# A change to a kernel

A Trainium2 kernel in Tile. Each change is traced through the code before it is run; then its result is given, and at the end why.

## The inputs

From the reference program:

~~~python
D_MODEL = 1024
BATCH = 1
SEQ = 2048
DEPTH = 2
CTX_LEN = 256
GRID_W = 64
EPS = 1e-6
F32 = jnp.float32
CONV_WIDTH = 512
SSM_WIDTH = 512
SSM_GROUP = 16
SSM_GROUPS = SSM_WIDTH // SSM_GROUP
SSM_STATE = 64
DT_MIN = 1e-3
DT_MAX = 1e-1
EVEN_IN = 4 * CONV_WIDTH + 2 * SSM_WIDTH
EVEN_MIX = CONV_WIDTH + SSM_WIDTH
MLA_HEADS = 16
QK_NOPE = 64
QK_ROPE = 32
QK_DIM = QK_NOPE + QK_ROPE
V_HEAD = 64
Q_LORA = 384
KV_LORA = 256
MLA_MIX = MLA_HEADS * V_HEAD
ODD_IN = Q_LORA + KV_LORA + QK_ROPE + MLA_MIX
ROPE_BASE = 10000.0
Q_BLOCK = 128
N_EVEN = (DEPTH + 1) // 2
N_ODD = DEPTH // 2
kernel_name = 'hybrid_conv_s5_mla_prefix_dit'
~~~

The reference program's inputs, by name, type and shape:

~~~text
x: float32 [1, 2048, 1024]
c: float32 [1, 1024]
ctx: float32 [1, 256, 1024]
c_ctx: float32 [1024]
mod_w: float32 [2, 1024, 3072]
mod_b: float32 [2, 3072]
norm_w: float32 [2, 1024]
e_w_in: float32 [1, 1024, 3072]
e_conv_w: float32 [1, 3, 512]
e_lam_re: float32 [1, 2, 32, 64]
e_lam_im: float32 [1, 2, 32, 64]
e_log_step: float32 [1, 2, 32]
e_b_re: float32 [1, 2, 32, 64, 16]
e_b_im: float32 [1, 2, 32, 64, 16]
e_c_re: float32 [1, 2, 32, 16, 64]
e_c_im: float32 [1, 2, 32, 16, 64]
e_d: float32 [1, 512]
e_glu_w: float32 [1, 512, 512]
e_glu_b: float32 [1, 512]
e_w_out: float32 [1, 1024, 1024]
o_w_in: float32 [1, 1024, 1696]
o_q_a_norm: float32 [1, 384]
o_w_uq: float32 [1, 384, 1536]
o_kv_a_norm: float32 [1, 256]
o_w_ukv: float32 [1, 256, 2048]
o_q_norm: float32 [1, 96]
o_k_norm: float32 [1, 96]
o_w_out: float32 [1, 1024, 1024]
~~~

## The kernel

This version passes the check below. Parts that the changes do not touch are left out, as marked.

~~~python
import math
from contextlib import ExitStack
import numpy as np
import concourse.bass as bass
import concourse.tile as tile
from concourse import mybir
from concourse.masks import make_identity
F32 = mybir.dt.float32
F32R = mybir.dt.float32r
F16 = mybir.dt.float16
I32 = mybir.dt.int32
AF = mybir.ActivationFunctionType
ALU = mybir.AluOpType
AX = mybir.AxisListType
PSUM = bass.MemoryType.PSUM
DRAM = bass.MemoryType.DRAM
P = 128
D = 1024
KD = D // P
NT = 2048
NCTX = 256
T = 8
CC = NCTX // T
NCH = (NCTX + NT) // T
# ... lines 25 to 28 left out
NH = 16
NOPE = 64
ROPE = 32
QD = 96
VH = 64
# ... lines 34 to 36 left out
PSH = 15.0 * math.log(2.0)
# ... lines 38 to 42 left out
LAGS = (12, 13, 15, 16)
# ... lines 44 to 49 left out
def hybrid_conv_s5_mla_kernel(tc, x, c, ctx, c_ctx, mod_w, mod_b, norm_w, e_w_in, e_conv_w, e_lam_re, e_lam_im,
# ... lines 51 to 55 left out
    V, S, GP, PE, SP = nc.vector, nc.scalar, nc.gpsimd, nc.tensor, nc.sync
    xl = x[0].rearrange("(b p j) d -> b p j d", p=P, j=T)
    xc = ctx[0].rearrange("(k j) d -> j k d", j=T)
    ol = out[0].rearrange("(b p j) d -> b p j d", p=P, j=T)
    with ExitStack() as top:
# ... lines 61 to 74 left out
        hd = dt("hd", [NH, P, D])
# ... lines 76 to 81 left out
        gd = dt("gd", [16, P, D])
# ... lines 83 to 86 left out
        def dma(out, in_, eng=None):
            (eng or SP).dma_start(out=plain(out), in_=plain(in_))
# ... lines 89 to 116 left out
        def rsqrt(pool, v, shape, tag, bufs=2):
# ... lines 118 to 127 left out
        dma(out=rows[0:8], in_=c[0].rearrange("(k p) -> k p", p=P))
        dma(out=rows[8:16], in_=c_ctx.rearrange("(k p) -> k p", p=P))
# ... lines 130 to 140 left out
        dma(out=rows[16:32], in_=mod_b[0, 0:2 * D].rearrange("(k p) -> k p", p=P))
        dma(out=rows[32:40], in_=norm_w[0].rearrange("(k p) -> k p", p=P))
# ... lines 143 to 159 left out
        def mods(L, blocks, mp, psp, tag, ahead, space):
            chunks = [(cb, k) for cb in blocks for k in range(KD)]
            tiles = []
# ... lines 163 to 170 left out
            for x_, (cb, k) in enumerate(chunks):
                load()
                mw = tiles[x_]
                if k == 0:
                    mb = mp.tile([1, 512], F32, name="mb")
# ... lines 176 to 187 left out
                if cb < 2 * D:
                    tp = psp.tile([P, 512], F32, name="psm", tag=tag)
                    PE.transpose(tp[:, 0:P], mrow, idf)
                    k0 = cb % D // P
# ... lines 192 to 211 left out
        with ExitStack() as l0:
# ... lines 213 to 215 left out
            turn_p = psum.enter_context(tc.tile_pool(name="turn", bufs=3, space=PSUM))
            mod_p = psum.enter_context(tc.tile_pool(name="mod", bufs=2, space=PSUM))
            acc_p = psum.enter_context(tc.tile_pool(name="acc0", bufs=3, space=PSUM))
            def turn():
                return turn_p.tile([P, 512], F32, name="turn", tag="turn")
# ... lines 221 to 419 left out
            def s5_prep(pp):
# ... lines 421 to 432 left out
                PW = pp.tile([P, 2, 2 * T + 1, G], F32, name="PW", bufs=1)
                with tc.tile_pool(name="pt", bufs=1, side="right") as pt:
# ... lines 435 to 455 left out
                for i in range(2):
                    pv = PW[:, i].rearrange("p k g -> p g k")
# ... lines 458 to 478 left out
                GB = 4
# ... lines 480 to 483 left out
                for g0 in range(0, G, GB):
                    gs = slice(g0, g0 + GB)
# ... lines 486 to 590 left out
            mp = mps.enter_context(tc.tile_pool(name="mp", bufs=2))
# ... lines 592 to 608 left out
            def m_col(n):
# ... lines 610 to 612 left out
                k0 = 2 * n
# ... lines 614 to 670 left out
            tp = turn()
            PE.transpose(tp[:, :NROW], rows, idf[:NROW, :NROW])
            V.tensor_copy(out=cols[:, 40:], in_=tp[:, 40:NROW])
            tp = turn()
# ... lines 675 to 711 left out
            def prep_all():
                with tc.tile_pool(name="pp", bufs=2, side="right") as pp:
                    yield from s5_prep(pp)
                with tc.tile_pool(name="pk", bufs=2, side="right") as pp:
# ... lines 716 to 769 left out
            def s5_quarter(q, qp):
# ... lines 771 to 788 left out
                for g in range(QS):
                    if g + 1 < QS:
                        xm[g + 1] = load(g + 1, xmd[g0 + g + 1].rearrange("p e i n -> p (e i) n"), "xmq", 4)
                    x_ = xm.pop(g)
# ... lines 793 to 798 left out
                    S.copy(out=St[0:64, :, g, 1:], in_=ps[0:64, :, 0:NC2])
                    S.copy(out=St[64:P, :, g, 1:C2 + 1], in_=ps[64:P, :, C2 - 1::-1])
                    S.copy(out=St[64:P, :, g, C2 + 1:], in_=ps[64:P, :, NC2 - 1:C2 - 1:-1])
                yield
                Sb = St[:, :, :, 1:].rearrange("p a g (b s) -> p a g b s", s=NS)
                def step(o, s, k, n):
                    sh = [P, 2, QS, n]
                    ar = AR[:, :, k, gsl, None].to_broadcast(sh)
                    ai = AI[:, :, k, gsl, None].to_broadcast(sh)
# ... lines 808 to 826 left out
                for g in range(QS):
                    e_ = GP if g in (0, 3, 5) else V
                    nm = "f" if e_ is V else "h"
                    ar = AR[:, :, None, 0:NS - 1, g0 + g].to_broadcast(sh)
                    ai = AI[:, :, None, 0:NS - 1, g0 + g].to_broadcast(sh)
                    E = Sb[:, :, g, 0:NB - 1, NS - 1:NS].to_broadcast(sh)
                    Er = Sb[:, ::-1, g, 0:NB - 1, NS - 1:NS].to_broadcast(sh)
# ... lines 834 to 841 left out
                for h_ in range(2):
                    R = qp.tile([P, 2, 4, NC2], F32, name="R", bufs=1)
                    h4 = slice(4 * h_, 4 * h_ + 4)
                    S.copy(out=R[0:64], in_=St[0:64, :, h4, 0:NC2])
                    S.copy(out=R[64:P, :, :, 0:C2], in_=St[64:P, :, h4, C2 - 1::-1])
                    yield
                    S.copy(out=R[64:P, :, :, C2:], in_=St[64:P, :, h4, NC2 - 1:C2 - 1:-1])
                    yield
                    yield
                    for gg in range(4):
# ... lines 852 to 854 left out
                        km, wm = mats.pop(g)
# ... lines 856 to 896 left out
            def glu_prep():
                gl = gls.enter_context(tc.tile_pool(name="glu1", bufs=1, side="right"))
# ... lines 899 to 921 left out
            mp1 = mps.enter_context(tc.tile_pool(name="mp1", bufs=2, side="right"))
            ms = mods_side(mp1)
# ... lines 924 to 929 left out
            for n in range(24):
                for k, _ in enumerate(in_product(n, 1, aT, wp)):
# ... lines 932 to 940 left out
                    if step % 5 in (0, 2, 3) and next(ms, "end") == "end" and not gens and gp is None:
# ... lines 942 to 944 left out
                    if gp is not None:
# ... lines 946 to 958 left out
            wt = pa.enter_context(tc.tile_pool(name="wA", bufs=1))
# ... lines 960 to 965 left out
            def a_load(kt):
                lt = kt - 2
# ... lines 968 to 973 left out
                else:
                    j, b = lt // 2, lt % 2
# ... lines 976 to 982 left out
            tiles = list(range(2, 18)) + [0, 1]
            with tc.tile_pool(name="glu", bufs=2, side="right") as gl:
# ... lines 985 to 998 left out
                for j in range(T):
# ... lines 1000 to 1004 left out
                    mx = mxs[j] = gl.tile([P, 4, NCH], F32, name="gm", bufs=3)
                    for n in range(4):
# ... lines 1007 to 1010 left out
                        S.activation(out=mx[:, n, :], in_=ps[:, :NCH], func=AF.Sigmoid, bias=glub[:, n:n + 1])
# ... lines 1012 to 1017 left out
                    if j == 5:
                        a_load(tiles[0])
# ... lines 1020 to 1029 left out
        with pa:
            acc_p = pa.enter_context(tc.tile_pool(name="accA", bufs=6, space=PSUM))
            tp_p = pa.enter_context(tc.tile_pool(name="tpA", bufs=2, space=PSUM))
            wk = pa.enter_context(tc.tile_pool(name="wkA", bufs=2))
            rowA = {}
            def gate_row(cnd):
                rowA[cnd] = wk.tile([P, D], F32, name="rowA", bufs=1)
# ... lines 1037 to 1041 left out
            NKV = NH * (NOPE + VH)
# ... lines 1043 to 1048 left out
            def at_tile(kt):
                a = big.tile([P, 2, KD, P], F32R, name="at", bufs=2)
# ... lines 1051 to 1059 left out
            def kv_prep(n):
                ns = slice(n * 512, (n + 1) * 512)
                w = s_tile([P, D]).rearrange("p (k h a n) -> p k h a n", k=2, a=2, n=VH)
                sq2 = s_tile([P, D])
                sq = sq2[:, 0:512].rearrange("p (k h n) -> p k h n", k=2, n=VH)
                dma(out=w.rearrange("p k h a n -> p k (h a n)"), in_=o_w_ukv[0][:, ns].rearrange("(k p) n -> p k n", p=P))
# ... lines 1066 to 1082 left out
                for k in range(2):
                    V.tensor_tensor(out=w[:, k, :, 1, :], in0=w[:, k, :, 1, :],
                                    in1=vsc.rearrange("p (h n) -> p h n", n=VH), op=ALU.mult)
                dma(out=kvd[:, :, ns].rearrange("k p n -> p k n"), in_=w.rearrange("p k h a n -> p k (h a n)"))
# ... lines 1087 to 1090 left out
            def a_out(kt):
                st = stA[kt]
                h = wk.tile([P, D], F32, name="hA")
# ... lines 1094 to 1096 left out
                for n in range(2):
                    ps = acc_p.tile([P, 512], F32, name="accA", tag="acc")
                    ns = slice(n * 512, (n + 1) * 512)
                    for k in range(KD):
                        mm3(ps, st["mh"][:, k, :], st["ml"][:, k, :], woh[:, k, ns], wol[:, k, ns], k == 0, k == KD - 1)
                    V.tensor_tensor(out=h[:, ns], in0=ps, in1=g_bc[:, ns], op=ALU.mult)
                GP.tensor_tensor(out=h, in0=h, in1=st["xt"], op=ALU.add)
                st["h"] = h
            def a_norm(kt):
                st = stA[kt]
                h = st["h"]
                ss = wk.tile([P, 1], F32, name="ssA")
                S.activation(out=st["xt"], in_=h, func=AF.Square, accum_out=ss)
                V.tensor_scalar(out=ss, in0=ss, scalar1=1.0 / D, scalar2=EPS, op0=ALU.mult, op1=ALU.add)
                r = rsqrt(wk, ss, [P, 1], "rA")
                an = wk.tile([P, D], F32, name="anA", bufs=1)
                V.tensor_scalar(out=an, in0=h, scalar1=r, scalar2=None, op0=ALU.mult)
                if kt >= 2:
                    dma(out=hd[kt - 2], in_=h)
                st["an"] = an
            def a_tr(kt):
                an = stA.pop(kt)["an"]
                cnd = 1 if kt < 2 else 0
                at = at_tile(kt)
                for k in range(0, KD, 4):
# ... lines 1122 to 1124 left out
                    pv = ps.rearrange("p (k n) -> p k n", k=4)
                    a = wk.tile([P, 4, P], F32, name="ea")
                    for kk in range(k, k + 4):
                        S.activation(out=a[:, kk - k], in_=pv[:, kk - k], func=AF.Identity,
                                     scale=scc[:, 1, cnd, kk:kk + 1], bias=shc[:, 1, cnd, kk:kk + 1])
                    split(at[:, 0, k:k + 4], at[:, 1, k:k + 4], a, V, GP if k else V)
                if kt >= 2:
                    dma(out=a1d[kt], in_=at)
            for n in range(19):
                if n < 17:
                    a_load(tiles[n + 1])
                if n < 18:
                    a_out(tiles[n])
                if 2 <= n < 10:
                    wi_prep(n - 2)
                elif 10 <= n < 14:
# ... lines 1141 to 1145 left out
                if n > 0:
                    a_tr(tiles[n - 1])
                if n < 18:
                    a_norm(tiles[n])
            dump("h", hd)
# ... lines 1151 to 1170 left out
        with ExitStack() as pb:
# ... lines 1172 to 1174 left out
            wt = pb.enter_context(tc.tile_pool(name="wB", bufs=1))
# ... lines 1176 to 1187 left out
            wk = pb.enter_context(tc.tile_pool(name="wkB", bufs=2))
# ... lines 1189 to 1198 left out
            def prep_uq():
                for k in range(3):
                    c_ = cols[:, 56 + k:57 + k]
                    for h_ in range(2):
# ... lines 1203 to 1205 left out
                        S.activation(out=uqh[:, k, s_], in_=w, func=AF.Copy, scale=c_)
                        V.scalar_tensor_tensor(out=uql[:, k, s_], in0=w, scalar=c_, in1=uqh[:, k, s_].bitcast(F32),
                                               op0=ALU.mult, op1=ALU.subtract)
            def b_load(kt):
                if kt > 2:
                    dma(out=at_tile(kt), in_=a1d[kt])
                stB[kt] = dict(at=ats[kt])
                if kt >= 2:
                    stB[kt]["rt"] = wk.tile([P, 2, 2, ROPE // 2], F32, name="rtA", bufs=3)
                    dma(out=stB[kt]["rt"], in_=rope_tab[kt - 2])
            def b_in(kt):
                st = stB[kt]
                at = st["at"]
                lat = kt >= 2
                ss3 = wk.tile([P, 3], F32, name="ss3")
                jk = wk.tile([P, QL], F32, name="jkA", bufs=1)
                pk = accB()[:, 0:KVL + ROPE]
                for k in range(KD):
                    mm3(pk, at[0][:, k], at[1][:, k], wi_k(0, k), wi_k(1, k), k == 0, k == KD - 1)
                S.activation(out=jk[:, :KVL], in_=pk[:, :KVL], func=AF.Square, accum_out=ss3[:, 1:2])
                S.activation(out=jk[:, :ROPE], in_=pk[:, KVL:], func=AF.Square, accum_out=ss3[:, 2:3])
                if lat:
                    pq = accB()[:, 0:QL]
                    for k in range(KD):
                        mm3(pq, at[0][:, k], at[1][:, k], wi_q(0, k), wi_q(1, k), k == 0, k == KD - 1)
# ... lines 1231 to 1235 left out
            def b_r3(kt):
# ... lines 1237 to 1239 left out
                stB[kt]["r3"] = yield from rsqrt_steps(wk, ss3, [P, 3], "r3", 2)
            def b_cn(kt):
                st = stB[kt]
                r3, pk = st["r3"], st["pk"]
                cn = wk.tile([P, NL], F32, name="cnA")
                S.activation(out=cn[:, QL:QL + KVL], in_=pk[:, :KVL], func=AF.Copy, scale=r3[:, 1:2])
# ... lines 1246 to 1248 left out
                if kt >= 2:
                    S.activation(out=cn[:, 0:QL], in_=st["pq"], func=AF.Copy, scale=r3[:, 0:1])
                    rt = st["rt"]
                    ro = wk.tile([P, 2, 2, ROPE // 2], F32, name="roA")
# ... lines 1253 to 1257 left out
                    rq = wk.tile([P, 2, 2, ROPE // 2], F32, name="rqB")
# ... lines 1259 to 1262 left out
            def b_tr(kt):
# ... lines 1264 to 1270 left out
                ck = wk.tile([P, 2, 2, P], F32R, name="ckA")
                pv = ps[:, 0:2 * P].rearrange("p (k n) -> p k n", k=2)
                S.copy(out=ck[:, 0], in_=pv)
                V.tensor_tensor(out=ck[:, 1], in0=pv, in1=ck[:, 0].bitcast(F32), op=ALU.subtract)
                krt = wk.tile([ROPE, 2, P], F32R, name="krtA")
                S.copy(out=krt[:, 0], in_=ps[0:ROPE, 2 * P:3 * P])
                V.tensor_tensor(out=krt[:, 1], in0=ps[0:ROPE, 2 * P:3 * P], in1=krt[:, 0].bitcast(F32), op=ALU.subtract)
                dma(out=krd[:, :, kt * P:(kt + 1) * P].rearrange("a r n -> r a n"), in_=krt)
                st["ck"] = ck
                if kt >= 2:
# ... lines 1281 to 1283 left out
                    cq = wk.tile([P, 2, 3, P], F32R, name="cqA", bufs=1)
                    pv = ps[:, 0:3 * P].rearrange("p (k n) -> p k n", k=3)
                    S.copy(out=cq[:, 0], in_=pv)
                    V.tensor_tensor(out=cq[:, 1], in0=pv, in1=cq[:, 0].bitcast(F32), op=ALU.subtract)
                    st["cq"] = cq
            def b_up(kt):
# ... lines 1290 to 1293 left out
                vt = vtp.tile([P, 18, 2 * VH + 1], F16, name="Vy", bufs=2)[:, 0:NH]
                GP.memset(vt[:, :, VH:VH + 1], 1.0)
                ns_ = 3 if lat else 1
                ssq = wk.tile([P, ns_, NH], F32, name="ssq%d" % ns_)
                for n in range(4):
                    ps = accB()
                    ns = slice(n * 512, (n + 1) * 512)
                    for k in range(2):
                        mm3(ps, ck[:, 0, k], ck[:, 1, k], kvh[:, k, ns], kvl[:, k, ns], k == 0, k == 1)
                    pv = ps.rearrange("p (h n) -> p h n", n=NOPE + VH)
                    hs = slice(4 * n, 4 * n + 4)
                    S.copy(out=kk_[:, hs, :], in_=pv[:, :, 0:NOPE])
                    S.copy(out=vt[:, hs, 0:VH], in_=pv[:, :, NOPE:])
                    V.tensor_tensor(out=vt[:, hs, VH + 1:], in0=pv[:, :, NOPE:], in1=vt[:, hs, 0:VH], op=ALU.subtract)
                    if n % 2:
                        sq = wk.tile([P, NH // 2, QD], F32, name="sqB", tag="sqB", bufs=1)[:, :, 0:NOPE]
# ... lines 1310 to 1315 left out
                def k_scale():
                    V.tensor_scalar(out=ssq, in0=ssq, scalar1=1.0 / NOPE, scalar2=EPS, op0=ALU.mult, op1=ALU.add)
                    r = yield from rsqrt_steps(wk, ssq.rearrange("p a h -> p (a h)"), [P, ns_ * NH], "rB%d" % ns_, 2)
                    (V if kt == 17 else GP).tensor_tensor(out=kk_, in0=kk_, in1=r[:, 0:NH, None].to_broadcast([P, NH, NOPE]),
# ... lines 1320 to 1326 left out
                qk = wk.tile([P, NH, QD], F32, name="qsb", bufs=1)
                for n in range(4):
                    ps = accB()[:, 0:384]
                    ns = slice(n * 384, (n + 1) * 384)
                    for k in range(3):
                        mm3(ps, cq[:, 0, k], cq[:, 1, k], uqh[:, k, ns], uql[:, k, ns], k == 0, k == 2)
                    S.copy(out=qk[:, 4 * n:4 * n + 4, :], in_=ps.rearrange("p (h n) -> p h n", n=QD))
                    if n % 2:
                        sq = wk.tile([P, NH // 2, QD], F32, name="sqB", tag="sqB", bufs=1)
# ... lines 1336 to 1343 left out
                GP.tensor_tensor(out=qn, in0=qk[:, :, 0:NOPE],
                                 in1=r[:, NH:2 * NH, None].to_broadcast([P, NH, NOPE]), op=ALU.mult)
# ... lines 1346 to 1350 left out
                er.tensor_tensor(out=qrv, in0=qk[:, :, NOPE:QD], in1=r[:, 2 * NH:, None].to_broadcast([P, NH, ROPE]),
                                 op=ALU.mult)
                sh_ = [P, NH, 2, ROPE // 2]
                er.tensor_tensor(out=qa, in0=qr[:, :, ::-1, :], in1=rq[:, 1][:, None].to_broadcast(sh_), op=ALU.mult)
                er.tensor_tensor(out=qr, in0=qr, in1=rq[:, 0][:, None].to_broadcast(sh_), op=ALU.mult)
                er.tensor_tensor(out=qr, in0=qr, in1=qa, op=ALU.add)
                st["qn"], st["qr"] = qn, qrv
            def evacT(src, wcol):
# ... lines 1359 to 1361 left out
                pv = ps.rearrange("p (k n) -> p k n", k=4)
# ... lines 1363 to 1365 left out
                if kind == "w":
                    t = wk.tile([P, 1024], F32R, name="tT")
# ... lines 1368 to 1370 left out
                if wcol is None:
                    S.copy(out=t[:, 0], in_=pv)
                    V.tensor_tensor(out=t[:, 1], in0=pv, in1=t[:, 0].bitcast(F32), op=ALU.subtract)
                else:
                    S.activation(out=t[:, 0], in_=pv, func=AF.Copy, scale=wcol)
                    V.scalar_tensor_tensor(out=t[:, 1], in0=pv, scalar=wcol, in1=t[:, 0].bitcast(F32),
                                           op0=ALU.mult, op1=ALU.subtract)
                return t
            def b_heads(kt):
                st = stB.pop(kt)
                lt = kt - 2
                ks = slice(kt * P, (kt + 1) * P)
                ls_ = slice(lt * P, (lt + 1) * P)
# ... lines 1384 to 1437 left out
            def first_gates():
                ws = []
                for s in range(4):
                    ws.append(wk.tile([P, 512], F32, name="wg"))
# ... lines 1442 to 1473 left out
        with ExitStack() as at_:
            s_p = at_.enter_context(tc.tile_pool(name="s_p", bufs=2, space=PSUM))
            t_p = at_.enter_context(tc.tile_pool(name="t_p", bufs=1, space=PSUM))
            o_p = at_.enter_context(tc.tile_pool(name="o_p", bufs=1, space=PSUM))
            f_p = at_.enter_context(tc.tile_pool(name="f_p", bufs=2, space=PSUM))
            wt = at_.enter_context(tc.tile_pool(name="wC", bufs=1))
            wk = at_.enter_context(tc.tile_pool(name="wkC", bufs=2))
# ... lines 1481 to 1485 left out
                    return wt.tile([P, 2, 512], F32, name="S", bufs=SBUFS - 4)
# ... lines 1487 to 1490 left out
            VW = 2 * VH + 1
            pshift = PSH / scale
            NP = 9
            DS, DE, DL, DP = LAGS
# ... lines 1495 to 1497 left out
            ready = {(qb, h // 2): NP * (i + 1) + DP + 3 for i, (_, h, qb) in enumerate(its)}
            NI = len(its)
            total = NI * NP
            half_t = total // 2
            agenda = {}
            state = {}
            now = [0]
            def later(n, phase, fn):
                agenda.setdefault((now[0] + n, phase), []).append(fn)
            def phase(name):
                for fn in agenda.pop((now[0], name), []):
# ... lines 1509 to 1514 stand in the diff
                    dma(out=w, in_=src)
                    raw.append((w, s, n, scaled))
            raw = []
            def w_split():
                w, s, n, scaled = raw.pop(0)
                def hi():
                    if scaled is None:
                        S.copy(out=wfs(0, s), in_=w)
                    else:
                        S.activation(out=wfs(0, s), in_=w, func=AF.Copy, scale=invc[:, scaled:scaled + 1])
                def lo():
                    if scaled is None:
                        GP.tensor_tensor(out=wfs(1, s), in0=w, in1=wfs(0, s).bitcast(F32), op=ALU.subtract)
                    else:
                        V.scalar_tensor_tensor(out=wfs(1, s), in0=w, scalar=invc[:, scaled:scaled + 1],
                                               in1=wfs(0, s).bitcast(F32), op0=ALU.mult, op1=ALU.subtract)
                if scaled is not None:
                    GP.tensor_tensor(out=w, in0=w, in1=g1[:, n], op=ALU.mult)
                later(1, "pre", hi)
                later(1, "post", lo)
# ... lines 1535 to 1537 left out
            def products(slots, jobs, ahead, first=0):
# ... lines 1539 to 1545 left out
                tiles = {}
                def fetch(m):
                    if m < len(jobs):
                        tiles[m] = jobs[m][0]()
                for m, (_, mats, evac, need) in enumerate(jobs):
                    if m not in tiles:
                        while need and need not in turned:
                            yield from idle(1)
                        fetch(m)
                        yield from idle(2)
# ... lines 1556 to 1578 stand in the diff
                    dma(out=a, in_=a1d[lt + 2])
# ... lines 1580 to 1589 stand in the diff
                j, b = lt // 2, lt % 2
                def load():
                    a = big.tile([P, 2, KD, P], F32R, name="at", bufs=2)
                    ht = (wt.tile([P, 512], F32, name="raw", bufs=4) if k1 == 6 else wk.tile([P, 512], F32, name="fo"))
                    dma(out=a[:, :, k0:k1], in_=atd[lt, :, :, k0:k1])
# ... lines 1595 to 1611 stand in the diff
                        dma(out=a[:, :kn * P], in_=ad[lt, :, cs])
                        dma(out=gt[:, :kn * P], in_=gd[lt, :, cs])
                        def gated(a=a, gt=gt, kn=kn):
# ... lines 1615 to 1621 stand in the diff
                            pv = ps[:, :kn * P].rearrange("p (k n) -> p k n", k=kn)
# ... lines 1623 to 1633 stand in the diff
            def gslots(n):
                return [(k, o_w_in[0][k * P:(k + 1) * P, NL + n * 512:NL + n * 512 + 512], n, None) for k in range(KD)]
            def kslots(k0):
                return [(4 * n + k - k0, wo[k * P:(k + 1) * P, n * 512:(n + 1) * 512], n, k)
                        for n in range(2) for k in range(k0, k0 + 4)]
            def out_jobs(l0_, l1_, k0, k1):
                return [out_job(lt, n, k0, k1) for lt in range(l0_, l1_) for n in range(2)]
            def side():
                yield from products(gslots(0), [gate_job(lt, 0) for lt in range(16)], gslots(1), first=4)
                yield from products(gslots(1), [gate_job(lt, 1) for lt in range(16)], kslots(0))
# ... lines 1644 to 1649 left out
            def load_v(i):
                g, h, _ = its[i]
                vt_[g, h] = vtp.tile([P, 18, 2 * VH + 1], F16, name="Vy", bufs=2)
# ... lines 1653 to 1657 left out
            def scores(i, p):
                g, h, qb = its[i]
                st = state.setdefault(i, {})
                q = qt[i]
                ps = s_p.tile([P, 2, 512], F32, name="s", tag="s")
                for a in range(2):
                    c_ = 2 * p + a
                    K = kt_[g, h][c_ // KP]
                    cs = slice(c_ % KP * P, (c_ % KP + 1) * P)
                    mm3(ps[:, a], K[:, 0, cs], K[:, 1, cs], q[:, 0], q[:, 1], True, True)
                st["ps", p] = ps
# ... lines 1669 to 1688 stand in the diff
            def max_r(i):
# ... lines 1690 to 1721 stand in the diff
                e = V if i == NI - 1 and p % 2 else GP
                e.tensor_tensor(out=st["pl", p], in0=st["S", p], in1=st["ph", p], op=ALU.subtract)
            def pv(i, p):
                st = state[i]
                g, h, qb = its[i]
                Vt = vt_[g, h]
                if p == 0:
                    st["O"] = o_p.tile([P, 512], F32, name="O", tag="O")
                ph, pl, O = st["ph", p], st["pl", p], st["O"]
                def part(r_, n):
                    return O[:, r_ * VW:r_ * VW + n]
                for a in range(2):
                    c_ = 2 * p + a
                    v_ = Vt[:, c_]
                    todo = [(pl, r_, v_[:, 0:VH + 1]) for r_ in range(4)]
                    todo += [(ph, 3, v_[:, 0:VH + 1]), (ph, 3, v_[:, VH + 1:])] + [(ph, r_, v_) for r_ in range(3)]
# ... lines 1738 to 1740 left out
            def finish(i):
                g, h, qb = its[i]
                O = state.pop(i)["O"]
                rl = wk.tile([P, 4, 1], F32, name="rl")
                V.reciprocal(out=rl[:, :, 0], in_=O[:, VH::VW])
                if h % 2 == 0:
                    apair[qb] = wk.tile([P, 4, 2, VH], F32, name="A%d" % (qb % 2), bufs=1)
# ... lines 1748 to 1756 stand in the diff
                    c0 = (h // 2) * P
                    later(1, "post", lambda: dma(out=ad[4 * qb:4 * qb + 4, :, c0:c0 + P].rearrange("t p n -> p t n"),
                                                 in_=ap_.rearrange("p t a n -> p t (a n)")))
            def tail(qb, t0, t1, t2):
                while now[0] < (t2 or t0) - 5:
                    yield
                gt = wk.tile([P, 512], F32, name="tg", bufs=2).rearrange("p (t n) -> p t n", n=P)
                dma(out=gt, in_=gd[4 * qb:4 * qb + 4, :, 7 * P:].rearrange("t p n -> p t n"))
                m = big.tile([P, 2, KD, P], F32R, name="at", bufs=2)
                hts = []
                for x_ in range(4):
                    while (4 * qb + x_, 6) not in turned:
                        yield
                    dma(out=m[:, :, x_:x_ + 1], in_=atd[4 * qb + x_, :, :, 6:7])
                def out(x_, ks, ends):
                    ht, lt = hts[x_], 4 * qb + x_
                    ps = s_p.tile([P, 2, 512], F32, name="s", tag="s")
                    for n in range(2):
                        for k in ks:
                            mm3(ps[:, n], m[:, 0, 4 * (k - 6) + x_], m[:, 1, 4 * (k - 6) + x_], wfs(0, k - 4 + 4 * n),
                                wfs(1, k - 4 + 4 * n), k == ks[0], k == ks[-1])
                    d = 1 if now[0] > total + DP else 2
                    later(d, "pre", lambda: V.tensor_tensor(out=ht, in0=ps, in1=ht, op=ALU.add))
# ... lines 1780 to 1792 stand in the diff
                        dma(out=hts[x_].rearrange("p a n -> p (a n)"), in_=hd[4 * qb + x_])
                        if qb == 3:
                            yield
                if qb == 3:
                    while now[0] < t2 - 2:
                        yield
                    yield from heads()
                    for x_ in range(4):
                        while now[0] < t2:
# ... lines 1802 to 1804 left out
                while now[0] < t0:
# ... lines 1806 to 1808 left out
                later(1 if qb == 2 else 0, "post", turn)
                yield
                if qb == 2:
                    while now[0] < t1 - 2:
                        yield
                    yield from heads()
                for x_ in range(4):
                    while now[0] < t1:
# ... lines 1817 to 1819 left out
            tails = [tail(2, total, total + 4, 0), tail(3, total + DP + 1, total + DP + 2, total + 8)]
# ... lines 1821 to 1826 left out
            def f_tile():
                return f_p.tile([P, 512], F32, name="fps", tag="f")
            headp.append(f_tile)
            h17 = b_heads(17)
            t = 0
            while t < total + DP + 2 or alive[0] or agenda or tails:
                now[0] = t
                i, p = divmod(t, NP)
# ... lines 1835 to 1840 stand in the diff
                    w_raw(gslots(0)[4:])
                if t == 7:
                    load_v(0)
                if t > 6:
                    side_step()
                next(tn, None)
                if t < total:
                    g, h, qb = its[i]
                    if p == 0 and i + 1 < NI:
                        load_q(i + 1)
                    if p in (1, 4, 7) and i + 1 < NI and its[i + 1][:2] != its[i][:2]:
                        if p == 1:
                            kt_[its[i + 1][:2]] = []
                        run_all(load_k(*its[i + 1][:2], p // 3))
                    if p == 7 and i and its[i][:2] != its[i - 1][:2]:
                        load_v(i)
# ... lines 1857 to 1888 stand in the diff
                if p == 1 and 1 <= i <= NI:
                    max_r(i - 1)
                x_ = at(DL)
# ... lines 1892 to 1903 stand in the diff
        'o_w_in', 'o_q_a_norm', 'o_w_uq', 'o_kv_a_norm', 'o_w_ukv', 'o_q_norm', 'o_k_norm', 'o_w_out']
_OUTS = [((1, 2048, 1024), 'float32')]
def _rope_table():
    grid_w, n_freq = 64, ROPE // 4
    t = np.arange(NT)
    inv = np.power(np.float32(10000.0), -np.arange(n_freq, dtype=np.float32) / np.float32(n_freq)).astype(np.float32)
    row = (t // grid_w).astype(np.float32)
# ... lines 1911 to 1933 left out
~~~

## The check

Each version is built for the chip and then run in the instruction-level simulator with its race detector on. The run must end, and the outputs must be finite and agree with the reference within bounds. A version can fail by a data race, a semaphore race, a deadlock, NaN or inf, wrong values, a read of memory that it has not written, or a refusal by the build. The simulator fills memory that was never written with NaN and refuses most reads of bytes that still belong to an earlier tile. Tile gives a tile its slot at its first write; tiles of one tag take their slots in the order in which the code first writes them, while other ready work may be reordered; a deadlock over slots is found when the kernel is built.

## Change 1, to the kernel above

~~~diff
--- before.py
+++ after.py
@@ -1509,6 +1509,16 @@
                     fn()
             def wfs(a, s):
                 return wf_tile(a, s)
+            held = [0]
+            turn_due = [False]
+            def f_get():
+                held[0] += 1
+                assert held[0] <= 2
+                return f_p.tile([P, 512], F32, name="fps", tag="f")
+            def f_put():
+                held[0] -= 1
+            def f_room():
+                return held[0] + turn_due[0] <= 1
             def w_raw(slots):
                 for s, src, n, scaled in slots:
                     w = wt.tile([P, 512], F32, name="raw", bufs=4)
@@ -1556,23 +1566,20 @@
                     a, rest = tiles.pop(m)
                     for x_, (k, s) in enumerate(mats):
                         yield
-                        while skip():
-                            yield
-                            yield
+                        while x_ == 0 and not f_room():
                             yield
                         if x_ == 0:
-                            ps = f_p.tile([P, 512], F32, name="fps", tag="f")
+                            ps = f_get()
                         mm3(ps, a[:, 0, k, :], a[:, 1, k, :], wfs(0, s), wfs(1, s), x_ == 0, x_ == len(mats) - 1)
                         yield
-                        if x_ == 0 and m + 1 < len(jobs) and (not jobs[m + 1][3] or jobs[m + 1][3] in turned):
+                        if m + 1 < len(jobs) and m + 1 not in tiles and not unstored and (
+                                not jobs[m + 1][3] or jobs[m + 1][3] in turned):
                             fetch(m + 1)
                         if x_ == len(mats) - 1:
                             evac(ps, rest)
                             if m == len(jobs) - 2:
                                 w_raw(ahead[:4])
                         yield
-            def skip():
-                return now[0] < half_t and now[0] % NP == 2
             def gate_job(lt, n):
                 def load():
                     a = big.tile([P, 2, KD, P], F32R, name="at", bufs=2)
@@ -1580,10 +1587,12 @@
                     return a, None
                 def evac(ps, _):
                     gs = wk.tile([P, 512], F32, name="fo")
+                    def gate():
+                        V.scalar_tensor_tensor(out=gs, in0=gs, scalar=1.0, in1=ps, op0=ALU.add, op1=ALU.mult)
+                        f_put()
                     later(1, "pre", lambda: S.activation(out=gs, in_=ps, func=AF.Tanh, scale=0.5))
-                    later(2, "pre", lambda: V.scalar_tensor_tensor(out=gs, in0=gs, scalar=1.0, in1=ps,
-                                                                   op0=ALU.add, op1=ALU.mult))
-                    later(3, "post", lambda: dma(out=gd[lt, :, n * 512:(n + 1) * 512], in_=gs))
+                    later(1, "mid", gate)
+                    later(2, "post", lambda: dma(out=gd[lt, :, n * 512:(n + 1) * 512], in_=gs))
                 return load, [(k, k) for k in range(KD)], evac, None
             def out_job(lt, n, k0, k1):
                 ns = slice(n * 512, (n + 1) * 512)
@@ -1595,17 +1604,27 @@
                     dma(out=ht, in_=hd[lt, :, ns])
                     return a, ht
                 def evac(ps, ht):
-                    later(1, "pre", lambda: V.tensor_tensor(out=ht, in0=ps, in1=ht, op=ALU.add))
-                    later(1, "post", lambda: dma(out=(ol[b, :, j, ns] if k1 == KD else hd[lt, :, ns]), in_=ht))
+                    def add():
+                        V.tensor_tensor(out=ht, in0=ps, in1=ht, op=ALU.add)
+                        f_put()
+                    def store():
+                        dma(out=(ol[b, :, j, ns] if k1 == KD else hd[lt, :, ns]), in_=ht)
+                        unstored.discard((lt, n))
+                    if k1 != 6:
+                        unstored.add((lt, n))
+                    later(1, "mid", add)
+                    later(1, "post", store)
                 return load, [(k, k % 4 + 4 * n) for k in range(k0, k1)], evac, (lt, k0)
+            unstored = set()
             turned = set()
+            turns_due = set()
             def turner():
                 for l0_, l1_, k0, k1, every in ((0, 8, 0, 4, 12), (0, 8, 4, 8, 6), (8, 16, 0, 4, 7), (8, 16, 4, 6, 4),
                                                 (8, 12, 6, 7, 3), (12, 16, 6, 7, 3)):
                     kn = k1 - k0
                     cs = slice(k0 * P, k1 * P)
                     for lt in range(l0_, l1_):
-                        while now[0] < max(ready[lt // 4, k] for k in range(k0, k1)):
+                        while now[0] < max(ready[lt // 4, k] for k in range(k0, k1)) or (now[0] + 5) % NP < 2:
                             yield
                         a = wk.tile([P, 512], F32, name="ta", bufs=3)
                         gt = wk.tile([P, 512], F32, name="tg", bufs=2)
@@ -1615,7 +1634,7 @@
                             GP.tensor_tensor(out=a[:, :kn * P], in0=a[:, :kn * P], in1=gt[:, :kn * P], op=ALU.mult)
                         later(3, "post", gated)
                         def turn(a=a, lt=lt, k0=k0, kn=kn):
-                            ps = f_p.tile([P, 512], F32, name="fps", tag="f")
+                            ps = f_get()
                             for k in range(kn):
                                 PE.transpose(ps[:, k * P:(k + 1) * P], a[:, k * P:(k + 1) * P], idf)
                             m = wk.tile([P, 2, 4, P], F32R, name="tm", bufs=1)
@@ -1623,11 +1642,14 @@
                             def store():
                                 dma(out=atd[lt, :, :, k0:k0 + kn], in_=m[:, :, :kn])
                                 turned.add((lt, k0))
+                            def low():
+                                V.tensor_tensor(out=m[:, 1, :kn], in0=pv, in1=m[:, 0, :kn].bitcast(F32), op=ALU.subtract)
+                                f_put()
                             later(1, "pre", lambda: S.copy(out=m[:, 0, :kn], in_=pv))
-                            later(1, "turn", lambda: V.tensor_tensor(out=m[:, 1, :kn], in0=pv,
-                                                                     in1=m[:, 0, :kn].bitcast(F32), op=ALU.subtract))
+                            later(1, "mid", low)
                             later(1, "post", store)
                         later(5, "turn", turn)
+                        turns_due.add(now[0] + 5)
                         for _ in range(every):
                             yield
             wo = o_w_out[0]
@@ -1669,20 +1691,27 @@
             def evac_s(i, p):
                 st = state[i]
                 st["S", p] = S_tile()
-                S.copy(out=st["S", p], in_=st.pop(("ps", p)))
+                if p == 0:
+                    V.tensor_copy(out=st["S", p], in_=st["ps", p])
+                else:
+                    S.copy(out=st["S", p], in_=st["ps", p])
             def run_max(i, p):
                 st = state[i]
-                sb = st["S", p]
+                ps = st.pop(("ps", p))
+                if p == 0:
+                    return
                 if p == 1:
                     st["rm"] = wk.tile([P, 2, 512], F32, name="rm", bufs=1)
-                    V.tensor_tensor(out=st["rm"], in0=sb, in1=st["S", 0], op=ALU.max)
-                elif p > 1:
-                    V.tensor_tensor(out=st["rm"], in0=sb, in1=st["rm"], op=ALU.max)
-                if p == NP - 1:
-                    V.tensor_tensor(out=st["rm"][:, 0], in0=st["rm"][:, 0], in1=st["rm"][:, 1], op=ALU.max)
+                rm = st["rm"]
+                if p < NP - 1:
+                    V.tensor_tensor(out=rm, in0=ps, in1=st["S", 0] if p == 1 else rm, op=ALU.max)
+                else:
+                    V.tensor_tensor(out=rm[:, 0], in0=ps[:, 0], in1=rm[:, 0], op=ALU.max)
+                    V.tensor_tensor(out=ps[:, 1], in0=ps[:, 1], in1=rm[:, 1], op=ALU.max)
+                    V.tensor_tensor(out=rm[:, 0], in0=ps[:, 1], in1=rm[:, 0], op=ALU.max)
             def max_a(i):
                 st = state[i]
-                ps = t_p.tile([P, 512], F32, name="t", tag="t")
+                ps = f_get()
                 for r_ in range(4):
                     PE.transpose(ps[:, r_ * P:(r_ + 1) * P], st["rm"][:, 0, r_ * P:(r_ + 1) * P], idf)
                 st["tm"] = ps
@@ -1690,32 +1719,30 @@
                 st = state[i]
                 mx = wk.tile([P, 4], F32, name="mx")
                 V.tensor_reduce(out=mx, in_=st["tm"].rearrange("p (r n) -> p r n", r=4), axis=AX.X, op=ALU.max)
-                V.tensor_scalar(out=mx, in0=mx, scalar1=-pshift, scalar2=None, op0=ALU.add)
-                st["mx"] = mx
+                f_put()
+                ms = wk.tile([P, 4], F32, name="ms")
+                later(1, "pre", lambda: S.activation(out=ms, in_=mx, func=AF.Copy, bias=-pshift))
+                st["mx"] = ms
             def max_b(i):
                 st = state[i]
                 mb = t_p.tile([P, 512], F32, name="t", tag="t")
                 for r_ in range(4):
                     PE.transpose(mb[:, r_ * P:(r_ + 1) * P], st["mx"][:, r_:r_ + 1].to_broadcast([P, P]), idf)
-                st["mb"] = wk.tile([P, 512], F32, name="mbs", bufs=1)
-                later(0, "copy", lambda: S.copy(out=st["mb"], in_=mb))
+                st["mb"] = mb
             def sub(i, p):
                 sb = state[i]["S", p]
-                e = GP if p == 4 and i < NI - 1 else V
-                e.tensor_tensor(out=sb, in0=sb, in1=state[i]["mb"][:, None, :].to_broadcast([P, 2, 512]),
+                V.tensor_tensor(out=sb, in0=sb, in1=state[i]["mb"][:, None, :].to_broadcast([P, 2, 512]),
                                 op=ALU.subtract)
             def exp_(i, p):
                 sb = state[i]["S", p]
                 S.activation(out=sb, in_=sb, func=AF.Exp, scale=scale)
-            PHE = [S, S, V, S, S, V, S, S, V]
             def p_hi(i, p):
                 st = state[i]
                 st["ph", p] = wk.tile([P, 2, 512], F16, name="ph", bufs=3)
-                e = PHE[p]
-                if e is S:
+                if i == NI - 1 and p % 3 == 2:
+                    V.tensor_copy(out=st["ph", p], in_=st["S", p])
+                else:
                     S.copy(out=st["ph", p], in_=st["S", p])
-                else:
-                    e.tensor_copy(out=st["ph", p], in_=st["S", p])
             def p_lo(i, p):
                 st = state[i]
                 st["pl", p] = wk.tile([P, 2, 512], F16, name="pl", bufs=3)
@@ -1748,9 +1775,9 @@
                 ap_ = apair[qb]
                 o = ap_[:, 0:3, h % 2, :]
                 O3 = O[:, 0:3 * VW].rearrange("p (r n) -> p r n", r=3)
-                V.tensor_copy(out=o, in_=O3[:, :, VH + 1:])
-                V.tensor_tensor(out=o, in0=O3[:, :, 0:VH], in1=o, op=ALU.add)
-                V.tensor_tensor(out=o, in0=o, in1=rl[:, 0:3].to_broadcast([P, 3, VH]), op=ALU.mult)
+                S.copy(out=o, in_=O3[:, :, VH + 1:])
+                V.tensor_tensor(out=O3[:, :, 0:VH], in0=O3[:, :, 0:VH], in1=o, op=ALU.add)
+                V.tensor_tensor(out=o, in0=O3[:, :, 0:VH], in1=rl[:, 0:3].to_broadcast([P, 3, VH]), op=ALU.mult)
                 V.tensor_scalar(out=ap_[:, 3, h % 2, :], in0=O[:, 3 * VW:3 * VW + VH], scalar1=rl[:, 3], scalar2=None,
                                 op0=ALU.mult)
                 if h % 2 and (qb < 2 or h < NH - 1):
@@ -1780,13 +1807,15 @@
                     if ends:
                         later(d, "copy", lambda: dma(out=ol[lt % 2, :, lt // 2, :], in_=ht.rearrange("p a n -> p (a n)")))
                 def turn():
-                    ps = f_p.tile([P, 512], F32, name="fps", tag="f")
+                    ps = f_get()
                     for r_ in range(4):
                         PE.transpose(ps[:, r_ * P:(r_ + 1) * P], gt[:, r_], idf)
                     pv_ = ps.rearrange("p (k n) -> p k n", k=4)
+                    def low():
+                        V.tensor_tensor(out=m[:, 1, 4:], in0=pv_, in1=m[:, 0, 4:].bitcast(F32), op=ALU.subtract)
+                        f_put()
                     later(1, "pre", lambda: S.copy(out=m[:, 0, 4:], in_=pv_))
-                    later(1, "turn", lambda: V.tensor_tensor(out=m[:, 1, 4:], in0=pv_, in1=m[:, 0, 4:].bitcast(F32),
-                                                             op=ALU.subtract))
+                    later(1, "mid", low)
                 def heads():
                     for x_ in range(4):
                         hts.append(S_tile())
@@ -1835,6 +1864,7 @@
                 def at(lag):
                     m = t - lag
                     return divmod(m, NP) if 0 <= m < total else None
+                turn_due[0] = t in turns_due or (p == 1 and 1 <= i <= NI)
                 phase("pre")
                 if t == 4:
                     run_all(k_last)
@@ -1857,32 +1887,30 @@
                     scores(i, p)
                 if t > 6:
                     side_step()
+                phase("mid")
                 phase("turn")
                 if p == 1 and 1 <= i <= NI:
                     max_a(i - 1)
-                if p == 2 and 1 <= i <= NI:
-                    max_b(i - 1)
+                turn_due[0] = False
+                x_ = at(DP + 1)
+                if x_ and x_[1] == NP - 1:
+                    finish(x_[0])
                 x_ = at(DP)
                 if x_:
                     pv(*x_)
                 x_ = at(1)
                 if x_:
                     evac_s(*x_)
+                    run_max(*x_)
                 if 2 <= t < 8:
                     next(h17, None)
-                x_ = at(DP + 1)
-                if x_ and x_[1] == NP - 1:
-                    finish(x_[0])
                 x_ = at(DE + 1)
-                if x_ and PHE[x_[1]] is S:
+                if x_:
                     p_hi(*x_)
                 x_ = at(DE)
                 if x_:
                     exp_(*x_)
                 phase("copy")
-                x_ = at(DE + 1)
-                if x_ and PHE[x_[1]] is not S:
-                    p_hi(*x_)
                 x_ = at(DS)
                 if x_:
                     sub(*x_)
@@ -1892,12 +1920,11 @@
                 if x_:
                     p_lo(*x_)
                 tails = [g_ for g_ in tails if next(g_, "end") != "end"]
-                x_ = at(1)
-                if x_:
-                    run_max(*x_)
                 phase("post")
                 if t > 6:
                     side_step()
+                if p == 2 and 1 <= i <= NI:
+                    max_b(i - 1)
                 t += 1
 _INS = ['x', 'c', 'ctx', 'c_ctx', 'mod_w', 'mod_b', 'norm_w', 'e_w_in', 'e_conv_w', 'e_lam_re', 'e_lam_im',
         'e_log_step', 'e_b_re', 'e_b_im', 'e_c_re', 'e_c_im', 'e_d', 'e_glu_w', 'e_glu_b', 'e_w_out',
~~~

### Trace

1. The hunks in order.
 - `held`, `turn_due`, `f_get`, `f_put`, `f_room`: a Python count over pool tag "f" (`f_p`, 2 slots, one bank each).
 - `products`: `skip` goes, `f_room` gates the first matmul, and the prefetch may happen at any `x_` if `unstored` is empty.
 - `gate_job`, `out_job`: readers of `ps` move to a new phase "mid", followed by `f_put`; `unstored` is kept.
 - `turner`: turns are kept off phases 0 and 1, and the low half moves to "mid".
 - `evac_s`/`run_max`: the running max reads PSUM tag "s" and, at p=8, writes it.
 - `max_a` moves from tag "t" to tag "f"; `max_r` gets a ScalarE subtraction into new tile `ms`; `max_b` keeps its result in PSUM tag "t"; tile `mbs` goes.
 - `sub` is VectorE only; `p_hi` is ScalarE except in the last item.
 - `finish` writes tile O in PSUM.
 - The tail's turn uses `f_get` and "mid".
 - Main loop: reordering, with `max_b` at the end of the step.

2. Can `assert held[0] <= 2` fire in `products`? The get follows `while x_ == 0 and not f_room()`, so held is at most 1 before it. No.

3. Can it fire in the turner's `turn`, in step s? `turn_due[0] = t in turns_due or ...` is set at the start of s. A product whose `evac` ran in s-1 is put back at s "mid", which comes before "turn". The product open at the end of s-1 counts 1. A further one would need held + 1 <= 1 during s, which is false. A turn from s-1 was put back at "mid" too. So held <= 1 and becomes 2. Closed.

4. Can `turn` and `max_a` meet? `max_a` runs at p=1. The turner refuses `(now[0] + 5) % NP < 2`, so a turn falls on p=2..8; one at p=8 is released at p=0 "mid". `max_a` takes its slot at p=1 and `max_r`, later in the same step, reads `st["tm"]` and calls `f_put`. At p=1, `turn_due` is also set by `(p == 1 and 1 <= i <= NI)`. Closed.

5. The tail turns run in "post", which `turn_due` does not name. For qb 2, t0 = total and the delay is 1, so about total+1, which is p=1 with i=NI: `turn_due` was set for the first two side steps, and the third follows "post". Held is at most 1 there. For qb 3 it is total+17 (DP=16). Two counted product tiles would need side work still running then, while `heads` loads the finished `hd` from total+6 on. The pacing in the omitted lines decides how much side work remains; nothing printed shows it late. `f_tile` for `h17` bypasses the count, but it is stepped only for 2 <= t < 8, and the first `max_a` is at t=10.

6. Slot order of tag "t": who holds `mb`? For item 0, `max_b` runs at t=11 at the end. `sub(0,0)` is at t=12 and `sub(0,8)` at t=20. `max_b(1)` is at t=20 too, after `sub` in the step. So the single slot is released by already issued reads, and TensorE's next transposes wait on VectorE, which waits on nothing later. For the last item, `max_b` is at total+2 and its subs run from total+3. No cycle.

7. `ms`: who writes before `max_b` reads? `max_r` at p=1 schedules `later(1, "pre", ... AF.Copy, bias=-pshift)`, so the write is traced at p=2 "pre", and `max_b` reads `st["mx"]` = `ms` at the end of p=2. The value is max minus pshift, as before. The Trainium skill states that ScalarE computes func(scale*in + bias) with immediates allowed.

8. `run_max`, first trips. Item 0: scores(0,0) at t=0; at t=1 VectorE copies `ps` to `S`, then `run_max` pops `ps` and returns. p=1: ScalarE copies, and VectorE takes the max of `ps` and `S[0]`, one PSUM input. Middle p=4: max(`ps`, `rm`). p=8: `rm[:,0]` takes `ps[:,0]`; then `ps[:,1]` = max(`ps[:,1]`, `rm[:,1]`) in place; then `rm[:,0]` takes it. All 18 blocks are covered. The skill's PSUM page allows VectorE 4-byte writes and one PSUM tensor input; both are kept.

9. Do ScalarE's copy of `ps` and VectorE's access to the same banks collide? Tile serialises same-bank pairs of two engines within a tensor, including the write at p=8 after the copy's read. The two "s" slots hold: scores at t, readers at t+1, next scores at t+1 in the other slot. `rm` (1 slot): `max_a` for item i at 9(i+1)+1, next first write at 9(i+1)+2. Fine.

10. `finish` before `pv`: for item 0, `pv(0,8)` is at t=24, `finish(0)` at t=25, and `pv(1,0)` at t=25 opens a new O in the single slot after it. O3 columns are 0..386; the write touches 0..63 of each 129, so the sums at column 64 stay, and `rl` has already read them. `o` is SBUF, written by ScalarE just before. `rl[:, 0:3]` is [P,3,1], broadcast to [P,3,64]. The result is (O_hi + O_lo) times rl, as before.

11. `p_hi` lag 14 now precedes `exp_` lag 13 in the step; its own `exp_` ran one step earlier. `p_lo` at 15 reads `ph` and S; `pv` at 16. Three `ph` slots suffice, since `pv` at lag 16 is traced before `p_hi` at lag 14. GpSimd no longer reads `mb`, which now lies in PSUM: legal.

12. Tag "fo" (2 slots): the prefetch of job m+1 now waits for `not unstored`, so job m-1's store is traced before the load that reuses its slot. The unguarded fallback fetch comes after job m's evac and holds two at most. The gate's store moves from 3 to 2 steps, easing the hand-over. Tag "tm": copied at "pre", low half at "mid", stored at "post" of one step, before any next turn.

13. Does pacing alter the order of `hd` stores against the tail's loads? A turn slips by at most two steps per row, while removing `skip` gives steps back. `need not in turned` still guards each product. The left-out `its` order keeps this from being counted exactly.

14. Weighing: no printed line shows a fault. The riskiest new access is `mb` read from the single "t" slot over nine steps, closed by `max_b` standing after `sub` at the end of the step. The remaining doubt is side-work pacing near the tails. The forecast is a pass.

Verdict before the run: it passes the check (chance of passing: 82 in 100).

### Result

The version passed the check. It also gave the right result on a Trainium2 chip.

## Why change 1 passed

A near version deadlocked:

~~~text
DeadlockException: Deadlock detected!
Tile fo_27024 (needed by I-27026, InstDMACopy from kernel.py::88) is waiting for a slot of tag 'fo' (without tag= or offset=, a tile's tag is its name) of pool 'wkC' (bufs=2); all of that tag's slots are held by fo_26749, fo_26871.
If the tiles on a line above must be live at the same time, raise bufs= for their tag or give some of them another tag.
  line 1950, in kernel: with tile.TileContext(nc) as tc:
~~~

From that version to this one:

~~~diff
--- before.py
+++ after.py
@@ -1573,5 +1573,6 @@
                         mm3(ps, a[:, 0, k, :], a[:, 1, k, :], wfs(0, s), wfs(1, s), x_ == 0, x_ == len(mats) - 1)
                         yield
-                        if x_ == 0 and m + 1 < len(jobs) and (not jobs[m + 1][3] or jobs[m + 1][3] in turned):
+                        if m + 1 < len(jobs) and m + 1 not in tiles and not unstored and (
+                                not jobs[m + 1][3] or jobs[m + 1][3] in turned):
                             fetch(m + 1)
                         if x_ == len(mats) - 1:
@@ -1607,7 +1608,13 @@
                         V.tensor_tensor(out=ht, in0=ps, in1=ht, op=ALU.add)
                         f_put()
+                    def store():
+                        dma(out=(ol[b, :, j, ns] if k1 == KD else hd[lt, :, ns]), in_=ht)
+                        unstored.discard((lt, n))
+                    if k1 != 6:
+                        unstored.add((lt, n))
                     later(1, "mid", add)
-                    later(1, "post", lambda: dma(out=(ol[b, :, j, ns] if k1 == KD else hd[lt, :, ns]), in_=ht))
+                    later(1, "post", store)
                 return load, [(k, k % 4 + 4 * n) for k in range(k0, k1)], evac, (lt, k0)
+            unstored = set()
             turned = set()
             turns_due = set()
~~~

The tightest place is tag "fo" (2 slots). An out job whose `k1` is not 6 holds one from its load to its store, traced at `later(1, "post", store)`. The passing line `m + 1 not in tiles and not unstored` lets job m+1 load only after job m-1's store is traced, so at most two tiles live.

The near version fetched at `x_ == 0` with no such test. Where `f_room` makes no wait, from job m-1's `evac` to that fetch is three resumes, and the loop prints three `side_step()` calls per step. If `evac` falls in either call before "post", the fetch comes in the same call of the next step, still before that step's store. A third "fo" is then wanted while jobs m-1 and m hold both slots. The message reports such a wait: "fo_27024 (needed by I-27026, InstDMACopy" with both held. The message names only tiles; in the printed code only an out job's load writes an "fo" first by DMA, and the repair, which holds that load back while an earlier out job's store is untraced, passed.

The kernel before the change had the same fetch. There a matmul took three yields and `skip` added three per round, so likely the call position never drifted to a bad one; `while x_ == 0 and not f_room(): yield` adds one at a time. The bodies of `idle` and `side_step` are left out. The slot rule comes from the message.

The trace in hindsight. Step 12 decided it: it names the "fo" tag, its two slots and `not unstored`, the very line the near version lacked. It does not say why the old fetch had become unsafe.

Step 1 is false where "readers of `ps` move to a new phase "mid"" covers `gate_job`: its Tanh, which reads `ps`, stays at `later(1, "pre", ...)`; only the multiply moves to "mid". Step 14's "riskiest new access" was another tile, while the near run broke on "fo".

Steps 5 and 13 rested on left-out lines for pacing near the tails; the pass settles both for this schedule, in the simulator and on the chip.

To carry over. When a change replaces a wait of a fixed number of yields in a software-pipelined generator, recount for each call position whether a prefetch can be traced before the store that frees its tag's slot.
